# A change to a kernel

A Trainium2 kernel in Tile. Each change is traced through the code before it is run; then its result is given, and at the end why.

## The inputs

From the reference program:

~~~python
D_MODEL = 2048
BATCH = 1
SEQ = 256
DEPTH = 1
D_MIX = D_MODEL
C_CONV = D_MIX // 2
HEAD_DIM = 64
N_HEADS = (D_MIX - C_CONV) // HEAD_DIM
N_KV = 2
GROUP = N_HEADS // N_KV
ATTN_W = N_HEADS * HEAD_DIM
KV_W = N_KV * HEAD_DIM
CONV_WIDTH = 31
WINDOW = 128
BLOCK = 128
LN_EPS = 1e-5
NEG_INF = -1e30
DEEPNORM_ALPHA = (2 * DEPTH) ** 0.25
DEEPNORM_BETA = (8 * DEPTH) ** -0.25
SPLIT_SIZES = (C_CONV, C_CONV, C_CONV, ATTN_W, KV_W, KV_W, ATTN_W)
D_IN = sum(SPLIT_SIZES)
SPLIT_POINTS = tuple(int(p) for p in np.cumsum(SPLIT_SIZES)[:-1])
DEPTH_2 = 2
N_A_LAYERS = DEPTH_2 // 2
N_B_LAYERS = DEPTH_2 - N_A_LAYERS
HEAD_DIM_2 = 128
N_HEADS_2 = D_MODEL // HEAD_DIM_2
N_KV_A = 4
GROUP_A = N_HEADS_2 // N_KV_A
IDX_HEADS = 16
IDX_DIM = 64
INDEX_TOPK = 256
PLE_DIM = 256
ROPE_THETA = 10000.0
A_BLOCK = 64
B_BLOCK = 128
DN_ALPHA = (2 * DEPTH_2) ** 0.25
DN_BETA = (8 * DEPTH_2) ** -0.25
ATTN_W_2 = N_HEADS_2 * HEAD_DIM_2
KV_W_A = N_KV_A * HEAD_DIM_2
NEG_BIG = -1e30
def setup_inputs(seed=0):
    out = dict(first_inputs(seed))
    for name, value in second_inputs(seed + 1).items():
        if name != "x":
            out[name + "_2"] = value
    return out
def setup_inputs(seed=0):
    import zlib
    import numpy as np
    out = dict(_drawn_inputs(seed))
    spreads = {}
    factors = {'b_in': 8.0,
     'conv_b': 8.0,
     'conv_ln_g': 4.219,
     'conv_ln_b': 24.898,
     'sinks': 58.457,
     'b_out': 3.775,
     'ln_b': 3.309}
    for name, (base, spread) in spreads.items():
        noise = np.random.default_rng([zlib.crc32(name.encode()), seed]).standard_normal(out[name].shape)
        drawn = base * np.exp(spread * noise) if base else spread * noise
        out[name] = __import__('jax').numpy.asarray(drawn.astype(out[name].dtype))
    for name, factor in factors.items():
        out[name] = (out[name] * factor).astype(out[name].dtype)
    return out
~~~

## The kernel

This version passes the check below.

~~~python
import math
from collections import deque
from contextlib import ExitStack
import numpy as np
import concourse.bass as bass
import concourse.tile as tile
from concourse import mybir
from concourse._compat import with_exitstack
from concourse.masks import make_identity
F32 = mybir.dt.float32
F32R = mybir.dt.float32r
I32 = mybir.dt.int32
AF = mybir.ActivationFunctionType
ALU = mybir.AluOpType
AX = mybir.AxisListType
P = 128
S = 256
D = 2048
KT = D // P
NB = D // 512
EPS = 1e-5
ALPHA1 = 2.0 ** 0.25
ALPHA2 = math.sqrt(2.0)
TAPS = 31
CONV_RATE = 4
BIG = 1e30
THETA = 10000.0
KPG = 2
LOW = tuple(range(8))
HIGH = tuple(range(8, 16))
ALL = tuple(range(16))
def _c(start, n):
    return ((start, n),)
CV, CG, CT, QQ, KK, VV, AG = 0, 1024, 2048, 3072, 4096, 4224, 4352
def _pairs(base, j):
    return tuple(r for i in range(4 * j, 4 * j + 4) for r in ((base + 64 * i, 64), (base + 512 + 64 * i, 64)))
CHUNKS_1 = {
    **{f"vg{c}": ((CV + 256 * c, 256), (CG + 256 * c, 256)) for c in range(4)},
    "kv": _c(KK, 256),
    "q0": _pairs(QQ, 0),
    "ag0": _pairs(AG, 0),
    "q1": _pairs(QQ, 1),
    "ag1": _pairs(AG, 1),
    "cg0": _c(CT, 512),
    "cg1": _c(CT + 512, 512),
}
CHUNKS_1 = {key: (ranges, ALL) for key, ranges in CHUNKS_1.items()}
CHUNKS_O1 = {f"{h}{c}": (_c(512 * c, 512), k) for h, k in (("a", HIGH), ("c", LOW)) for c in range(4)}
QI, WI, KI = 5120, 6144, 6160
CHUNKS_2 = {
    "i0": (_c(QI, 384), ALL),
    "i1": (_c(QI + 384, 384), ALL),
    "i2": ((*_c(QI + 768, 256), (WI, 16), (KI, 64)), ALL),
    "k": (_c(2048, 512), ALL),
    "v": (_c(2560, 512), ALL),
    **{f"{n}{c}": (_c(o + 512 * c, 512), ALL) for c in range(4) for n, o in (("q", 0), ("g", 3072))},
}
CHUNKS_SQ = {f"{c}": (_c(512 * c, 512), ALL) for c in range(4)}
CHUNKS_PLE = {f"{c}": (_c(512 * c, 512), (0, 1)) for c in range(4)}
CHUNKS_KV = {f"{n}{c}": (_c(o + 512 * c, 512), ALL) for c in range(4) for n, o in (("k", 0), ("v", 2048))}
CHUNKS_QB = {f"{n}{c}": (_c(o + 512 * c, 512), ALL) for c in range(4) for n, o in (("q", 0), ("g", 2048))}
STREAMS = {
    "w_in": CHUNKS_1,
    "w_out": CHUNKS_O1,
    "w_in_a_2": CHUNKS_2,
    "w_out_a_2": CHUNKS_SQ,
    "w_ple0": CHUNKS_PLE,
    "w_gate0": CHUNKS_SQ,
    "w_kv_b_2": CHUNKS_KV,
    "w_q_b_2": CHUNKS_QB,
    "w_out_b_2": CHUNKS_SQ,
    "w_ple1": CHUNKS_PLE,
    "w_gate1": CHUNKS_SQ,
}
def _cols(ranges):
    return sum(n for _, n in ranges)
def _column_tiles(chunks):
    out, at = {}, 0
    for key, (ranges, _) in chunks.items():
        out[key] = at
        at += _cols(ranges) // P
    return out
def _offsets(chunks):
    out, at = {}, 0
    for key, (ranges, kts) in chunks.items():
        out[key] = at
        at += _cols(ranges) * P * len(kts)
    return out, at
class Side:
    def __init__(self):
        self.lanes = {}
    def add(self, gen, rate=1, lane="main"):
        self.lanes.setdefault(lane, deque()).append([gen, rate])
    def _step(self, q):
        gen, rate = q[0]
        for _ in range(rate):
            try:
                next(gen)
            except StopIteration:
                q.popleft()
                return
    def pump(self):
        for q in self.lanes.values():
            if q:
                self._step(q)
    def drain(self, lane=None):
        for name, q in self.lanes.items():
            while q and lane in (None, name):
                self._step(q)
@with_exitstack
def tile_net(ctx: ExitStack, tc: tile.TileContext, t: dict, out: bass.AP):
    nc = tc.nc
    ctx.enter_context(nc.allow_low_precision("operands split into exact parts"))
    const = ctx.enter_context(tc.tile_pool(name="const", bufs=1))
    units = ctx.enter_context(tc.tile_pool(name="units", bufs=30))
    half = ctx.enter_context(tc.tile_pool(name="half", bufs=11))
    wraw = ctx.enter_context(tc.tile_pool(name="wraw", bufs=4))
    whi = ctx.enter_context(tc.tile_pool(name="whi", bufs=4))
    wlo = ctx.enter_context(tc.tile_pool(name="wlo", bufs=4))
    small = ctx.enter_context(tc.tile_pool(name="small", bufs=4))
    acc = ctx.enter_context(tc.tile_pool(name="acc", bufs=4, space=bass.MemoryType.PSUM))
    aux = ctx.enter_context(tc.tile_pool(name="aux", bufs=4, space=bass.MemoryType.PSUM))
    side = Side()
    offsets = {name: _offsets(chunks)[0] for name, chunks in STREAMS.items()}
    count = [0]
    def uid(s):
        count[0] += 1
        return f"{s}_{count[0]}"
    def unit(shape=(P, 2, 512), dt=F32):
        return units.tile(list(shape), dt, tag="u", name=uid("u"))
    def short(shape=(P, 384), dt=F32):
        return half.tile(list(shape), dt, tag="h", name=uid("h"))
    def bank(name, n=512):
        return aux.tile([P, n], F32, tag="aux", name=uid(name))
    ident = const.tile([P, P], F32, name="ident")
    make_identity(nc, ident)
    identr = const.tile([P, P], F32R, name="identr")
    nc.vector.tensor_copy(identr, ident)
    eps = const.tile([P, 1], F32, name="eps")
    nc.vector.memset(eps, EPS)
    ones_mean = const.tile([P, P], F32, name="ones_mean")
    nc.vector.memset(ones_mean, 1.0 / 1024.0)
    mask1 = const.tile([P, 384], F32, name="mask1")
    nc.gpsimd.memset(mask1, 0.0)
    def keep(ap, base, cm, step, op, fill):
        nc.gpsimd.affine_select(
            out=ap, in_=ap, pattern=[[step, ap.shape[-1]]], compare_op=op, fill=fill, base=base,
            channel_multiplier=cm,
        )
    keep(mask1[:, 0:128], 0, 1, -1, ALU.is_ge, -BIG)
    keep(mask1[:, 128:256], 0, -1, 1, ALU.is_gt, -BIG)
    keep(mask1[:, 256:384], 0, 1, -1, ALU.is_ge, -BIG)
    mask2 = const.tile([P, 384], F32, name="mask2")
    nc.gpsimd.memset(mask2, -BIG)
    keep(mask2[:, 0:128], 0, 1, -1, ALU.is_ge, -2 * BIG)
    keep(mask2[:, 256:384], 0, 1, -1, ALU.is_ge, -2 * BIG)
    m3f = short((P, P))
    nc.gpsimd.memset(m3f, 0.0)
    keep(m3f, 0, -1, 1, ALU.is_gt, -BIG)
    mask3 = const.tile([P, P], F32R, name="mask3")
    nc.vector.tensor_copy(mask3, m3f)
    trif = short((P, P))
    nc.gpsimd.memset(trif, -1.0)
    negones = const.tile([P, P], F32R, name="negones")
    nc.vector.tensor_copy(negones, trif)
    keep(trif, 0, 1, -1, ALU.is_ge, 0.0)
    negtri = const.tile([P, P], F32R, name="negtri")
    nc.vector.tensor_copy(negtri, trif)
    def split_w(raw, n):
        hi = whi.tile([P, KPG * n], F32R, tag="hi", name=uid("whi"))
        lo = wlo.tile([P, KPG * n], F32R, tag="lo", name=uid("wlo"))
        nc.scalar.copy(hi, raw)
        nc.vector.tensor_tensor(lo, raw, hi.bitcast(F32), ALU.subtract)
        return hi, lo
    def granules(stream, key, events):
        ranges, kts = STREAMS[stream][key]
        n = _cols(ranges)
        src = t[stream]
        at = offsets[stream][key]
        for g in range(0, len(kts), KPG):
            if events and g in events:
                events[g]()
            raw = wraw.tile([P, KPG * n], F32, tag="raw", name=uid("raw"))
            nc.sync.dma_start(
                raw,
                bass.AP(tensor=src.tensor, offset=src.offset + at, ap=[[KPG * n, P], [1, KPG * n]]),
            )
            at += P * KPG * n
            hi, lo = split_w(raw, n)
            for j in range(KPG):
                ws = slice(j * n, (j + 1) * n)
                yield kts[g + j], g + j == 0, g + j == len(kts) - 1, hi[:, ws], lo[:, ws]
            side.pump()
    def gemm(stream, key, act, events=None):
        n = _cols(STREAMS[stream][key][0])
        ps = [acc.tile([P, 512], F32, tag="acc", name=uid("acc")) for _ in range(2)]
        for kt, first, last, wh, wl in granules(stream, key, events):
            for tt in range(2):
                ah, al = act(kt, slice(tt * P, (tt + 1) * P))
                o = ps[tt][:, :n]
                nc.tensor.matmul(o, ah, wh, start=first, stop=False)
                nc.tensor.matmul(o, ah, wl, start=False, stop=False)
                nc.tensor.matmul(o, al, wh, start=False, stop=last)
        return [p[:, :n] for p in ps]
    def gemm_T(stream, key, act):
        nf = _cols(STREAMS[stream][key][0]) // P
        ps = [acc.tile([P, 2, S], F32, tag="acc", name=uid("acc")) for _ in range(nf // 2)]
        for kt, first, last, wh, wl in granules(stream, key, None):
            ah, al = act(kt, slice(0, S))
            for f in range(nf):
                o = ps[f // 2][:, f % 2, :]
                fs = slice(f * P, (f + 1) * P)
                nc.tensor.matmul(o, wh[:, fs], ah, start=first and f % 2 == 0, stop=False)
                nc.tensor.matmul(o, wh[:, fs], al, start=False, stop=False)
                nc.tensor.matmul(o, wl[:, fs], ah, start=False, stop=last and f % 2 == 1)
        return ps
    class Act:
        def __init__(self, kts=ALL):
            quarters = sorted({kt // 4 for kt in kts})
            self.hi = {q: unit((P, 4, S), F32R) for q in quarters}
            self.lo = {q: unit((P, 4, S), F32R) for q in quarters}
        def __call__(self, kt, s):
            q, k = divmod(kt, 4)
            return self.hi[q][:, k, s], self.lo[q][:, k, s]
        def put(self, kt, n, src):
            q, k = divmod(kt, 4)
            hi, lo = self.hi[q][:, k:k + n, :], self.lo[q][:, k:k + n, :]
            nc.scalar.copy(hi, src)
            nc.vector.tensor_tensor(lo, src, hi.bitcast(F32), ALU.subtract)
    def transposes(blocks):
        pt = bank("pt")
        for i, b in enumerate(blocks):
            nc.tensor.transpose(pt[:, i * P:(i + 1) * P], b, ident)
        return pt
    def transpose_into(act, kt, nat, f0, n=2):
        blocks = [nat[:, tt, f0 + k * P:f0 + (k + 1) * P] for k in range(n) for tt in range(2)]
        pt = transposes(blocks)
        act.put(kt, n, pt[:, :n * S].rearrange("p (k s) -> p k s", k=n))
    def turn_T(dst, nat, blocks):
        for k in range(0, blocks, 2):
            m = min(2, blocks - k)
            pt = transposes([nat[:, tt, (k + i) * P:(k + i + 1) * P] for i in range(m) for tt in range(2)])
            nc.scalar.copy(dst[:, k:k + m, :], pt[:, :m * S].rearrange("p (k s) -> p k s", k=m))
    def row(src, at, n):
        r = short((P, n))
        nc.sync.dma_start(
            r, bass.AP(tensor=src.tensor, offset=src.offset + at, ap=[[0, P], [1, n]])
        )
        return r
    def rsqrt(out_, var, new):
        l, r, h = new(), new(), new()
        nc.scalar.activation(l, var, AF.Ln, bias=eps)
        nc.scalar.activation(r, l, AF.Exp, scale=-0.5)
        nc.vector.tensor_scalar(h, var, EPS, -0.5, ALU.add, ALU.mult)
        nc.vector.tensor_tensor(l, r, r, ALU.mult)
        nc.vector.tensor_tensor(l, l, h, ALU.mult)
        nc.vector.scalar_tensor_tensor(out_, l, 1.5, r, ALU.add, ALU.mult)
    class Norm:
        def __init__(self, z, g, b, at):
            self.z, self.g, self.b, self.at = z, g, b, at
            self.stats = [small.tile([P, NB, 6], F32, tag=f"st{tt}", name=uid("st"), bufs=1) for tt in range(2)]
        def stat(self, tt, c):
            nc.vector.bn_stats(self.stats[tt][:, c, :], self.z[c][:, tt, :])
        def rows(self):
            self.gr = [row(self.g, self.at + c * 512, 512) for c in range(2)]
            self.br = [row(self.b, self.at + c * 512, 512) for c in range(2)]
        def apply(self, act):
            mv, rs = [], []
            for tt in range(2):
                m = small.tile([P, 2], F32, tag=f"mv{tt}", name=uid("mv"), bufs=1)
                nc.vector.bn_aggr(m, self.stats[tt])
                r = small.tile([P, 1], F32, tag=f"rs{tt}", name=uid("rs"), bufs=1)
                rsqrt(r, m[:, 1:2], lambda: small.tile([P, 1], F32, tag="nt", name=uid("nt"), bufs=6))
                mv.append(m)
                rs.append(r)
            for c in range(NB):
                if c < 2:
                    g, b = self.gr[c], self.br[c]
                else:
                    g = row(self.g, self.at + c * 512, 512)
                    b = row(self.b, self.at + c * 512, 512)
                for tt in range(2):
                    zz = self.z[c][:, tt, :]
                    nc.vector.scalar_tensor_tensor(zz, zz, mv[tt][:, 0:1], g, ALU.subtract, ALU.mult)
                    nc.vector.scalar_tensor_tensor(zz, zz, rs[tt], b, ALU.mult, ALU.add)
                for k in range(0, 4, 2):
                    transpose_into(act, c * 4 + k, self.z[c], k * P)
    xact = Act()
    for q in range(4):
        raw = unit((P, 4, S))
        for k in range(0, 4, 2):
            nc.sync.dma_start(raw[:, k:k + 2, :], t["xT"][:, 4 * q + k:4 * q + k + 2, :])
            xact.put(4 * q + k, 2, raw[:, k:k + 2, :])
    convw = const.tile([P, 8, TAPS], F32, name="convw")
    nc.gpsimd.dma_start(convw, t["conv_w"])
    convp = const.tile([P, 3, 8], F32, name="convp")
    nc.gpsimd.dma_start(convp, t["conv_p"])
    sink = const.tile([P, 16], F32, name="sink")
    nc.gpsimd.dma_start(sink, bass.AP(tensor=t["sinks"].tensor, offset=t["sinks"].offset, ap=[[0, P], [1, 16]]))
    nsink = const.tile([P, 16], F32, name="nsink")
    nc.vector.tensor_scalar(nsink, sink, -1.0, None, ALU.mult)
    tiles1 = _column_tiles(CHUNKS_1)
    bias1 = const.tile([P, 42], F32, name="bias1")
    nc.gpsimd.dma_start(bias1, t["b_in"])
    def projected(key, out_, func, skip=0):
        ps = gemm_T("w_in", key, xact)
        for f in range(skip, 2 * len(ps)):
            b = tiles1[key] + f
            nc.scalar.activation(out_[:, f - skip, :], ps[f // 2][:, f % 2, :], func, bias=bias1[:, b:b + 1])
        return ps
    hT = [unit((P, 4, S)) for _ in range(2)]
    cacc = [unit((P, 4, S)) for _ in range(2)]
    def conv(ct):
        h, o = hT[ct // 4][:, ct % 4, :], cacc[ct // 4][:, ct % 4, :]
        for d in range(TAPS):
            w = convw[:, ct, TAPS - 1 - d:TAPS - d]
            if d == 0:
                nc.vector.tensor_scalar(o, h, w, convp[:, 0, ct:ct + 1], ALU.mult, ALU.add)
            else:
                nc.vector.scalar_tensor_tensor(o[:, d:], h[:, :S - d], w, o[:, d:], ALU.mult, ALU.add)
            yield
    def glu(c):
        sg = short((P, 2, S))
        ps = projected(f"vg{c}", sg, AF.Sigmoid, 2)
        for f in range(2):
            ct, b = 2 * c + f, tiles1[f"vg{c}"] + f
            nc.vector.scalar_tensor_tensor(
                hT[ct // 4][:, ct % 4, :], ps[0][:, f, :], bias1[:, b:b + 1], sg[:, f, :], ALU.add, ALU.mult
            )
            side.add(conv(ct), CONV_RATE, "conv")
    QUERIES = (slice(0, 128), slice(128, 384))
    def soften(heads, mask, scale):
        n = len(heads)
        sc = unit((P, n, 384))
        negm = small.tile([P, n, 2], F32, tag="negm", name=uid("negm"))
        den = small.tile([P, n, 2], F32, tag="den", name=uid("den"))
        for i, (q, k, h) in enumerate(heads):
            ps = bank("s", 384)
            nc.tensor.matmul(ps[:, 0:128], q[:, 0:128], k[:, 0:128], start=True, stop=True)
            nc.tensor.matmul(ps[:, 128:384], q[:, 128:256], k, start=True, stop=True)
            for tt, cs in enumerate(QUERIES):
                nc.vector.tensor_tensor_reduce(
                    sc[:, i, cs], ps[:, cs], mask[:, cs], -scale, 3e38 if h is None else nsink[:, h:h + 1],
                    ALU.add, ALU.min, negm[:, i, tt:tt + 1],
                )
        yield
        es = small.tile([P, n, 2], F32, tag="es", name=uid("es"))
        for i, (q, k, h) in enumerate(heads):
            for tt, cs in enumerate(QUERIES):
                nc.scalar.activation(
                    sc[:, i, cs], sc[:, i, cs], AF.Exp, bias=negm[:, i, tt:tt + 1], scale=-1.0,
                    accum_out=den[:, i, tt:tt + 1],
                )
            if h is not None:
                nc.scalar.activation(es[:, i, :], negm[:, i, :], AF.Exp, bias=sink[:, h:h + 1])
        if heads[0][2] is not None:
            nc.vector.tensor_tensor(den, den, es, ALU.add)
        nc.vector.reciprocal(den, den)
        for i in range(n):
            for tt, cs in enumerate(QUERIES):
                nc.vector.tensor_scalar(sc[:, i, cs], sc[:, i, cs], den[:, i, tt:tt + 1], None, ALU.mult)
        yield
        out_ = []
        for i in range(n):
            pt = bank("pT", 384)
            for b in range(3):
                nc.tensor.transpose(pt[:, b * P:(b + 1) * P], sc[:, i, b * P:(b + 1) * P], ident)
            pb = short()
            nc.scalar.copy(pb, pt)
            out_.append(pb)
        yield out_
    def weigh(o, v, p, first=True, last=True):
        nc.tensor.matmul(o, v[0], p[:, 0:256], start=first, stop=False)
        nc.tensor.matmul(o[:, 128:256], v[1], p[:, 256:384], start=False, stop=last)
    def gate_into(act, kt, n, o, gate):
        y = short((P, n, S))
        nc.vector.tensor_tensor(y, o, gate, ALU.mult)
        act.put(kt, n, y)
    yact = Act(HIGH)
    qT = [unit((P, 4, S)) for _ in range(2)]
    kvT = short((P, 2, S))
    v1 = short((P, 2, P))
    sagT = {}
    def attn1(i):
        rows = (slice(0, 64), slice(64, 128))
        gen = soften([(qT[i // 4][r, i % 4, :], kvT[r, 0, :], 8 * j + i) for j, r in enumerate(rows)], mask1, 0.125)
        for probs in gen:
            yield
        while i // 4 not in sagT:
            yield
        po = bank("o1", S)
        for r, p in zip(rows, probs):
            weigh(po[r, :], [v1[:, tt, r] for tt in range(2)], p)
        gate_into(yact, 8 + i, 1, po.rearrange("p (k s) -> p k s", k=1), sagT[i // 4][:, i % 4:i % 4 + 1, :])
        yield
    cgT = [unit((P, 4, S)) for _ in range(2)]
    def conv_norm():
        pm = bank("cm", S)
        for ct in range(8):
            nc.tensor.matmul(pm, ones_mean, cacc[ct // 4][:, ct % 4, :], start=ct == 0, stop=ct == 7)
        mean = short((P, S))
        nc.scalar.copy(mean, pm)
        yield
        pv = bank("cv", S)
        for ct in range(8):
            o = cacc[ct // 4][:, ct % 4, :]
            nc.vector.tensor_tensor(o, o, mean, ALU.subtract)
            sq = short((P, S))
            nc.scalar.activation(sq, o, AF.Square)
            nc.tensor.matmul(pv, ones_mean, sq, start=ct == 0, stop=ct == 7)
            if ct % 4 == 3:
                yield
        var = short((P, S))
        nc.scalar.copy(var, pv)
        rs = short((P, S))
        rsqrt(rs, var, lambda: short((P, S)))
        yield
        for ct in range(8):
            o = cacc[ct // 4][:, ct % 4, :]
            nc.vector.tensor_tensor(o, o, rs, ALU.mult)
            nc.scalar.activation(o, o, AF.Silu, bias=convp[:, 2, ct:ct + 1], scale=convp[:, 1, ct:ct + 1])
            nc.vector.tensor_tensor(o, o, cgT[ct // 4][:, ct % 4, :], ALU.mult)
            cact.put(ct, 1, cacc[ct // 4][:, ct % 4:ct % 4 + 1, :])
            if ct % 2:
                yield
    def residual(c):
        for tt in range(2):
            nc.sync.dma_start(z[c][:, tt, :], t["x"][tt * P:(tt + 1) * P, c * 512:(c + 1) * 512])
        br = row(t["b_out"], c * 512, 512)
        for tt in range(2):
            zz = z[c][:, tt, :]
            nc.vector.scalar_tensor_tensor(zz, zz, ALPHA1, br, ALU.mult, ALU.add)
    z = {}
    glu(0)
    glu(1)
    glu(2)
    glu(3)
    projected("kv", kvT, AF.Identity)
    pt = transposes([kvT[:, 1, tt * P:(tt + 1) * P] for tt in range(2)])
    nc.scalar.copy(v1, pt[:, :S].rearrange("p (k s) -> p k s", k=2))
    for j in range(2):
        projected(f"q{j}", qT[j], AF.Identity)
        for i in range(4 * j, 4 * j + 4):
            side.add(attn1(i), 1, "ab"[i % 2])
        sag = unit((P, 4, S))
        projected(f"ag{j}", sag, AF.Silu)
        sagT[j] = sag
    for j in range(2):
        projected(f"cg{j}", cgT[j], AF.Silu)
    cact = Act(LOW)
    side.add(conv_norm(), 1, "conv")
    def y1(kt, s):
        return cact(kt, s) if kt < 8 else yact(kt, s)
    side.drain("a")
    side.drain("b")
    for c in range(NB):
        z[c] = unit()
        residual(c)
        ps = gemm("w_out", f"a{c}", y1)
        for tt in range(2):
            nc.vector.tensor_tensor(z[c][:, tt, :], z[c][:, tt, :], ps[tt], ALU.add)
    side.drain()
    ln = Norm(z, t["ln_g"], t["ln_b"], 0)
    for c in range(NB):
        ps = gemm("w_out", f"c{c}", y1)
        for tt in range(2):
            nc.vector.tensor_tensor(z[c][:, tt, :], z[c][:, tt, :], ps[tt], ALU.add)
            ln.stat(tt, c)
    class Ple:
        def __init__(self, i):
            self.i = i
            raw = short((P, 2, S))
            nc.sync.dma_start(raw, t["pT"][i])
            self.hi = short((P, 2, S), F32R)
            self.lo = short((P, 2, S), F32R)
            nc.scalar.copy(self.hi, raw)
            nc.vector.tensor_tensor(self.lo, raw, self.hi.bitcast(F32), ALU.subtract)
            self.o = {}
        def act(self, kt, s):
            return self.hi[:, kt, s], self.lo[:, kt, s]
        def chunk(self, c):
            ps = gemm(f"w_ple{self.i}", str(c), self.act)
            self.o[c] = unit()
            for tt in range(2):
                nc.scalar.copy(self.o[c][:, tt, :], ps[tt])
    def block_end(i, yact, w_out, pre, final):
        ln = Norm(z, t["ln_g_2"], t["ln_b_2"], i * D)
        for c in range(NB):
            ps = gemm(w_out, str(c), yact, {12: side.drain} if c == 0 else None)
            if c == NB - 1:
                ln.rows()
            for tt in range(2):
                nc.vector.scalar_tensor_tensor(z[c][:, tt, :], z[c][:, tt, :], ALPHA2, ps[tt], ALU.mult, ALU.add)
                ln.stat(tt, c)
        for c in pre:
            ple[i].chunk(c)
        nact = Act()
        ln.apply(nact)
        xn = None if final else Act()
        for c in range(NB):
            cs = slice(c * 512, (c + 1) * 512)
            ps = gemm(f"w_gate{i}", str(c), nact)
            for tt in range(2):
                sg = short((P, 512))
                zz = z[c][:, tt, :]
                nc.scalar.activation(sg, ps[tt], AF.Sigmoid)
                nc.vector.tensor_tensor(sg, sg, ple[i].o[c][:, tt, :], ALU.mult)
                nc.vector.tensor_tensor(zz, zz, sg, ALU.add)
                if final:
                    nc.sync.dma_start(out[tt * P:(tt + 1) * P, cs], zz)
            if not final:
                for k in range(0, 4, 2):
                    transpose_into(xn, c * 4 + k, z[c], k * P)
        return xn
    ple = {}
    ple[0] = Ple(0)
    ln.rows()
    ple[0].chunk(0)
    ple[0].chunk(1)
    posi = const.tile([P, 2], I32, name="posi")
    nc.gpsimd.dma_start(posi, t["pos"])
    posf = const.tile([P, 2], F32, name="posf")
    nc.vector.tensor_copy(posf, posi)
    inv = short((P, 64))
    nc.gpsimd.dma_start(inv, t["inv"])
    ang = short((P, 2, 64))
    turn = short((P, 2, 64))
    for tt in range(2):
        nc.vector.tensor_scalar(ang[:, tt, :], inv, posf[:, tt:tt + 1], None, ALU.mult)
    MAGIC = 12582912.0
    nc.vector.tensor_scalar(turn, ang, 1.0 / (2 * math.pi), MAGIC, ALU.mult, ALU.add)
    nc.vector.tensor_scalar(turn, turn, MAGIC, None, ALU.subtract)
    C1 = 6.28125
    C2 = round((2 * math.pi - C1) * 2 ** 20) / 2 ** 20
    C3 = 2 * math.pi - C1 - C2
    for cc in (C1, C2, C3):
        nc.vector.scalar_tensor_tensor(ang, turn, -cc, ang, ALU.mult, ALU.add)
    LIM = 3.1415925
    nc.vector.tensor_scalar(ang, ang, -LIM, LIM, ALU.max, ALU.min)
    cos = const.tile([P, 2, 64], F32, name="cos")
    sin = const.tile([P, 2, 2, 64], F32, name="sin")
    halfpi = const.tile([P, 1], F32, name="halfpi")
    nc.vector.memset(halfpi, math.pi / 2)
    nc.scalar.activation(sin[:, :, 1, :], ang, AF.Sin)
    nc.scalar.activation(turn, ang, AF.Abs)
    nc.scalar.activation(cos, turn, AF.Sin, bias=halfpi, scale=-1.0)
    nc.vector.tensor_scalar(sin[:, :, 0, :], sin[:, :, 1, :], -1.0, None, ALU.mult)
    cosi = const.tile([P, 2, 32], F32, name="cosi")
    sini = const.tile([P, 2, 2, 32], F32, name="sini")
    nc.vector.tensor_copy(cosi, cos[:, :, 0:64:2])
    nc.vector.tensor_copy(sini, sin[:, :, :, 0:64:2])
    def rope(dst, src, tt, heads, hd):
        cs, sn = (cos, sin) if hd == 64 else (cosi, sini)
        x = src.rearrange("p (h r d) -> p h r d", r=2, d=hd)
        o = dst.rearrange("p (h r d) -> p h r d", r=2, d=hd)
        w = short((P, heads, 2, hd))
        nc.vector.tensor_tensor(
            o, x, cs[:, tt, :].unsqueeze(1).unsqueeze(1).broadcast_to([P, heads, 2, hd]), ALU.mult
        )
        for r in range(2):
            nc.vector.tensor_tensor(
                w[:, :, r, :], x[:, :, 1 - r, :],
                sn[:, tt, r, :].unsqueeze(1).broadcast_to([P, heads, hd]), ALU.mult,
            )
        nc.vector.tensor_tensor(o, o, w, ALU.add)
    xact = Act()
    ln.apply(xact)
    qiT = [unit((P, 3, S)), unit((P, 3, S)), unit((P, 2, S))]
    kiT = const.tile([P, S], F32, name="kiT")
    wi = const.tile([P, 2, 16], F32, name="wi")
    idx, work, bias2 = short(), short(), short()
    for c, heads in ((0, 6), (1, 6), (2, 4)):
        ps = gemm("w_in_a_2", f"i{c}", xact)
        nat = unit((P, 2, heads * 64))
        for tt in range(2):
            rope(nat[:, tt, :], ps[tt][:, :heads * 64], tt, heads, 32)
        turn_T(qiT[c], nat, heads // 2)
        if c == 2:
            kd = short((P, 2, 128))
            for tt in range(2):
                nc.vector.tensor_scalar(wi[:, tt, :], ps[tt][:, 256:272], 1.0 / 32.0, None, ALU.mult)
                rope(kd[:, tt, 0:64], ps[tt][:, 272:336], tt, 1, 32)
                nc.vector.tensor_copy(kd[:, tt, 64:128], kd[:, tt, 0:64])
            pt = transposes([kd[:, tt, :] for tt in range(2)])
            nc.scalar.copy(kiT, pt[:, :S])
    def index():
        for h in range(16):
            rows = slice(64 * (h % 2), 64 * (h % 2) + 64)
            ps = bank("ix", 384)
            qh = qiT[h // 2 // 3][:, h // 2 % 3, :]
            nc.tensor.matmul(ps[:, 0:128], qh[rows, 0:128], kiT[rows, 0:128], start=True, stop=True)
            nc.tensor.matmul(ps[:, 128:384], qh[rows, 128:256], kiT[rows, :], start=True, stop=True)
            r = short()
            nc.scalar.activation(r, ps, AF.Relu)
            for tt, cs in ((0, slice(0, 128)), (1, slice(128, 384))):
                w = wi[:, tt, h:h + 1]
                if h == 0:
                    nc.vector.tensor_scalar(idx[:, cs], r[:, cs], w, None, ALU.mult)
                else:
                    nc.vector.scalar_tensor_tensor(idx[:, cs], r[:, cs], w, idx[:, cs], ALU.mult, ALU.add)
            if h % 2:
                yield
        keep(idx[:, 0:128], 0, 1, -1, ALU.is_ge, -BIG)
        keep(idx[:, 256:384], 0, 1, -1, ALU.is_ge, -BIG)
        nc.vector.tensor_copy(work, idx)
        for r in range(8):
            for cs in (slice(0, 128), slice(128, 384)):
                m8 = small.tile([P, 8], F32, tag="m8", name=uid("m8"))
                nc.vector.max(m8, work[:, cs])
                nc.vector.match_replace(out=work[:, cs], in_to_replace=m8, in_values=work[:, cs], imm_value=-3e38)
            if r % 2:
                yield
        nc.vector.tensor_tensor(work, work, idx, ALU.not_equal)
        nc.vector.scalar_tensor_tensor(bias2, work, BIG, mask2, ALU.mult, ALU.add)
        yield
    side.add(index())
    kT2 = unit((P, 4, S))
    ps = gemm("w_in_a_2", "k", xact)
    nat = unit()
    for tt in range(2):
        rope(nat[:, tt, :], ps[tt], tt, 4, 64)
    turn_T(kT2, nat, 4)
    v2 = unit()
    ps = gemm("w_in_a_2", "v", xact)
    for tt in range(2):
        nc.scalar.copy(v2[:, tt, :], ps[tt])
    yact = Act()
    SCALE2 = 128.0 ** -0.5
    def attn2(qT2, c, heads, sgT):
        gen = soften([(qT2[:, h, :], kT2[:, c, :], None) for h in heads], bias2, SCALE2)
        for probs in gen:
            yield
        while c not in sgT:
            yield
        po = bank("o2").rearrange("p (k s) -> p k s", k=2)
        for i, p in enumerate(probs):
            weigh(po[:, i, :], [v2[:, tt, c * P:(c + 1) * P] for tt in range(2)], p, i == 0, i == 1)
        gate_into(yact, 4 * c + heads[0], 2, po, sgT[c][:, heads[0]:heads[0] + 2, :])
        yield
    def silu_chunk(stream, key, act):
        ps = gemm_T(stream, key, act)
        sg = unit((P, 4, S))
        for f in range(2):
            nc.scalar.activation(sg[:, 2 * f:2 * f + 2, :], ps[f], AF.Silu)
        return sg
    sgT = {}
    for c in range(4):
        ps = gemm("w_in_a_2", f"q{c}", xact)
        nat = unit()
        for tt in range(2):
            rope(nat[:, tt, :], ps[tt], tt, 4, 64)
        qT2 = unit((P, 4, S))
        turn_T(qT2, nat, 4)
        side.add(attn2(qT2, c, (0, 1), sgT), 1, "a")
        side.add(attn2(qT2, c, (2, 3), sgT), 1, "b")
        sgT[c] = silu_chunk("w_in_a_2", f"g{c}", xact)
    xact = block_end(0, yact, "w_out_a_2", (2, 3), False)
    yact = Act()
    def attn3(qT3, kT3, c, heads, v3, sgT):
        zs, ws = [], []
        for h in heads:
            zz = bank("z", 384)
            nc.tensor.matmul(zz[:, 0:256], kT3[:, h, 0:128], qT3[:, h, :], start=True, stop=False)
            nc.tensor.matmul(zz[:, 256:384], kT3[:, h, 128:256], qT3[:, h, 128:256], start=False, stop=False)
            nc.tensor.matmul(zz[:, 0:128], identr, mask3, start=False, stop=False)
            nc.tensor.matmul(zz[:, 256:384], identr, mask3, start=False, stop=True)
            e, sp = short(), short()
            sh, sl = short(dt=F32R), short(dt=F32R)
            nc.scalar.activation(e, zz, AF.Abs)
            nc.scalar.activation(e, e, AF.Exp, scale=-1.0)
            nc.scalar.activation(e, e, AF.Ln, bias=1.0)
            nc.vector.scalar_tensor_tensor(sp, zz, 0.0, e, ALU.max, ALU.add)
            nc.scalar.copy(sh, sp)
            nc.vector.tensor_tensor(sl, sp, sh.bitcast(F32), ALU.subtract)
            zs.append((zz, sh, sl))
            yield
        for zz, sh, sl in zs:
            for j, s in enumerate((sh, sl)):
                nc.tensor.matmul(zz, negtri, s, start=False, stop=False, skip_group_check=True)
                nc.tensor.matmul(zz[:, 128:256], negones, s[:, 256:384], start=False, stop=j == 1, skip_group_check=True)
            w = short()
            nc.scalar.activation(w, zz, AF.Exp)
            ws.append(w)
            yield
        while c not in sgT:
            yield
        po = bank("o3").rearrange("p (k s) -> p k s", k=2)
        for i, (h, w) in enumerate(zip(heads, ws)):
            weigh(po[:, i, :], [v3[c][:, tt, h * P:(h + 1) * P] for tt in range(2)], w, i == 0, i == 1)
        gate_into(yact, 4 * c + heads[0], 2, po, sgT[c][:, heads[0]:heads[0] + 2, :])
        yield
    sgT, v3 = {}, {}
    for c in range(4):
        kq = []
        for stream, name in (("w_kv_b_2", "k"), ("w_q_b_2", "q")):
            ps = gemm_T(stream, f"{name}{c}", xact)
            dst = unit((P, 4, S))
            for f in range(2):
                if name == "q":
                    nc.scalar.activation(dst[:, 2 * f:2 * f + 2, :], ps[f], AF.Copy, scale=SCALE2)
                else:
                    nc.scalar.copy(dst[:, 2 * f:2 * f + 2, :], ps[f])
            kq.append(dst)
        side.add(attn3(kq[1], kq[0], c, (0, 1), v3, sgT), 1, "a")
        side.add(attn3(kq[1], kq[0], c, (2, 3), v3, sgT), 1, "b")
        ps = gemm("w_kv_b_2", f"v{c}", xact)
        vv = unit()
        for tt in range(2):
            nc.scalar.copy(vv[:, tt, :], ps[tt])
        v3[c] = vv
        sgT[c] = silu_chunk("w_q_b_2", f"g{c}", xact)
    ple[1] = Ple(1)
    block_end(1, yact, "w_out_b_2", range(4), True)
def _pack(w, chunks):
    parts = []
    for ranges, kts in chunks.values():
        n = _cols(ranges)
        a = np.concatenate([w[:, s:s + m] for s, m in ranges], axis=1) if len(ranges) > 1 else w[:, ranges[0][0]:ranges[0][0] + n]
        a = a.reshape(-1, P, n)[list(kts)]
        a = a.reshape(len(kts) // KPG, KPG, P, n).transpose(0, 2, 1, 3)
        parts.append(np.ascontiguousarray(a).reshape(-1))
    return np.concatenate(parts)
def _y_rows():
    return np.concatenate([np.arange(1024)] + [
        np.arange(1024 + 64 * h, 1088 + 64 * h) for i in range(8) for h in (i, 8 + i)
    ])
def _layout(i):
    i = {k: np.asarray(v) for k, v in i.items()}
    mats = {
        "w_in": i["w_in"][0],
        "w_out": i["w_out"][0][_y_rows()],
        "w_in_a_2": i["w_in_a_2"][0],
        "w_out_a_2": i["w_out_a_2"][0],
        "w_ple0": i["w_ple_2"][0],
        "w_ple1": i["w_ple_2"][1],
        "w_gate0": i["w_ple_gate_2"][0],
        "w_gate1": i["w_ple_gate_2"][1],
        "w_kv_b_2": i["w_kv_b_2"],
        "w_q_b_2": i["w_q_b_2"][0],
        "w_out_b_2": i["w_out_b_2"][0],
    }
    a = {name: _pack(mats[name], chunks) for name, chunks in STREAMS.items()}
    a["x"] = i["x"][0]
    a["xT"] = i["x"][0].T.reshape(KT, P, S).transpose(1, 0, 2)
    a["pT"] = i["p_2"][:, 0].transpose(0, 2, 1).reshape(2, 2, P, S).transpose(0, 2, 1, 3)
    a["conv_w"] = i["conv_w"][0].T.reshape(8, P, TAPS).transpose(1, 0, 2)
    a["conv_p"] = np.stack([i[n][0].reshape(8, P).T for n in ("conv_b", "conv_ln_g", "conv_ln_b")], axis=1)
    b = i["b_in"][0]
    a["b_in"] = np.concatenate([b[s:s + n] for r, _ in CHUNKS_1.values() for s, n in r]).reshape(-1, P).T
    for n in ("sinks", "b_out", "ln_g", "ln_b"):
        a[n] = i[n][0]
    a["ln_g_2"] = i["ln_g_2"].reshape(-1)
    a["ln_b_2"] = i["ln_b_2"].reshape(-1)
    a["pos"] = i["positions_2"][0].reshape(2, P).T
    a["inv"] = np.tile((THETA ** (-np.arange(64) / 64)).astype(np.float32), (P, 1))
    return {k: np.ascontiguousarray(v) for k, v in a.items()}
def kernel(**inputs):
    import concourse.bacc as bacc
    from concourse.bass_utils import run_bass_kernel_spmd
    arrays = _layout(inputs)
    nc = bacc.Bacc("TRN2", target_bir_lowering=False, num_devices=1)
    t = {
        n: nc.dram_tensor(f"in_{n}", a.shape, mybir.dt.from_np(a.dtype), kind="ExternalInput").ap()
        for n, a in arrays.items()
    }
    out = nc.dram_tensor("out", (S, D), F32, kind="ExternalOutput").ap()
    with tile.TileContext(nc) as tc:
        tile_net(tc, t, out)
    r = run_bass_kernel_spmd(nc, [{f"in_{n}": a for n, a in arrays.items()}], core_ids=[0])
    return r.results[0]["out"].reshape(1, S, D)
~~~

## The check

Each version is built for the chip and then run in the instruction-level simulator with its race detector on. The run must end, and the outputs must be finite and agree with the reference within bounds. A version can fail by a data race, a semaphore race, a deadlock, NaN or inf, wrong values, a read of memory that it has not written, or a refusal by the build. The simulator fills memory that was never written with NaN and refuses most reads of bytes that still belong to an earlier tile. Tile gives a tile its slot at its first write; tiles of one tag take their slots in the order in which the code first writes them, while other ready work may be reordered; a deadlock over slots is found when the kernel is built.

## Change 1, to the kernel above

~~~diff
--- before.py
+++ after.py
@@ -22,7 +22,7 @@
 ALPHA1 = 2.0 ** 0.25
 ALPHA2 = math.sqrt(2.0)
 TAPS = 31
-CONV_RATE = 4
+CONV_RATE = 3
 BIG = 1e30
 THETA = 10000.0
 KPG = 2
@@ -89,6 +89,7 @@
 class Side:
     def __init__(self):
         self.lanes = {}
+        self.tick = 0
     def add(self, gen, rate=1, lane="main"):
         self.lanes.setdefault(lane, deque()).append([gen, rate])
     def _step(self, q):
@@ -100,8 +101,9 @@
                 q.popleft()
                 return
     def pump(self):
-        for q in self.lanes.values():
-            if q:
+        self.tick += 1
+        for name, q in self.lanes.items():
+            if q and (name == "conv" or (self.tick % 2 == 0) == (name == "a")):
                 self._step(q)
     def drain(self, lane=None):
         for name, q in self.lanes.items():
~~~

### Trace

1. The diff, hunk by hunk.
- `CONV_RATE` 4 to 3: fewer conv taps per pump, touching `hT`, `cacc`, `convw`.
- `Side.__init__` gains `self.tick = 0`, a Python integer.
- `pump` raises `tick` and steps "conv" on every tick, "a" on even ticks, and every other lane on odd ticks. This moves the trace order of `attn1`, `index`, `attn2`, `attn3` and their tiles in tags "u", "h", "aux". `drain` is untouched. No new chip instruction or operand appears.

2. Conv rate. A `conv` generator has 31 yields, so 32 `next` calls end it: 8 pumps at rate 4, 11 at rate 3. Eight of them need 88 pumps. After `glu(0)` come vg1 to vg3 (24), kv (8), q0/ag0/q1/ag1 (32) and cg0/cg1 (16), 80 in all. So seven convs end and the eighth is three pumps in when `side.add(conv_norm(), 1, "conv")` runs. Could `conv_norm` read unfinished `cacc`? The lane is one deque and `_step` takes `q[0]`, so `conv_norm` follows the last tap. The a-chunks give 4 × 4 = 16 pumps, and the bare `side.drain()` precedes `gemm("w_out", f"c{c}", y1)`, the first reader of `cact`. Closed.

3. Longer life of `hT`. Units live in the a-chunks: `hT` 1, `cacc` 2, `cgT` 2, `yact` 4, `cact` 4, `z` up to 4, which is 17 of 30, since `xact` is last read in cg1. No slot wait arises from these.

4. `attn1` on half rate. `side.drain("a")` and `side.drain("b")` run after both `sagT` entries exist and before any a-chunk reads `yact`. At most two `probs` pairs, `kvT`, `v1` and a `y` hold "h" slots, 7 of 11. Closed.

5. Lane "main". `side.add(index())` uses the default lane. On odd ticks the test `(self.tick % 2 == 0) == (name == "a")` is `False == False`, so main steps; on even ticks it does not. Steps needed by `index`: 8 (one per two heads), then 4 (one per two of the eight `nc.vector.max` rounds); the thirteenth writes `nc.vector.scalar_tensor_tensor(bias2, work, BIG, mask2, ALU.mult, ALU.add)`. Is `bias2` written before its first reader?

6. Ticks by hand. vg 32, kv 8, q/ag 32, cg 16: 88. w_out a and c: 120. Two PLE chunks of one granule each: 122. i0, i1, i2: 146. `index` is added here. Chunks k, v, q0 give 8 pumps each: ticks 147 to 170. Odd ticks among them: 147, 149, …, 169, which is 12. The twelfth step ends at the yield for `r = 7`, so `bias2` is still unwritten. Under the earlier pump, 16 pumps in k and v sufficed for the 13 steps.

7. After q0 the code adds `attn2(qT2, c, (0, 1), sgT)` to "a" and `(2, 3)` to "b", then `silu_chunk` pumps. Tick 171 is odd: "b" and "main" step. The dict order is insertion order: "conv" in `glu(0)`, then "a", "b" in the q loop, then "main". So "b" steps first. Its `soften` runs `nc.vector.tensor_tensor_reduce(sc[:, i, cs], ps[:, cs], mask[:, cs], ...)` with `mask` being `bias2`, four times, before main's thirteenth step writes it later in the same tick.

8. Does another line write `bias2` earlier? `idx, work, bias2 = short(), short(), short()` only makes tiles; a slot comes at the first write, which is in `index`. No `drain` lies between `side.add(index())` and tick 171. Dependencies follow the traced order, so the later write becomes a write after the read and cannot supply the read. The read is of a tile never written.

9. Remaining places. `attn2` for later chunks: each lane gets 8 steps per 16 pumps against six needed, one of them after `sgT[c]` appears, so c = 0 to 2 land during the next q chunk; c = 3 is covered by `{12: side.drain}` before kt 12. `attn3`: steps 1 to 4 fall in v and g; c = 2 gates during k3/q3, so kt 8 to 11 are ready. Its score banks are at most two per lane, 4 of 4 in "aux", and a lane's own are released before its `po`. No further fault appears there.

10. Weighing. The conv, `attn1` and `attn3` pacing closes by FIFO or drain. The `bias2` read is fixed by Python's trace order, hence certain on every schedule. Heads 2 and 3 of chunk 0 use a mask nobody has written; NaN would only be a consequence of that read. The forecast is failure by a read of unwritten memory.

Verdict before the run: it reads memory that it has not written, or goes out of bounds (chance of passing: 3 in 100).

### Result

The version read memory that it had not written, or went out of bounds.

~~~text
RuntimeError: Attempt to read data for sbuf tensor h_616_4380 (id: 552) accessed memory that's potentially conflicting with
  - h_780_5204 (line 134, id: 686)
~~~

## Trying a fix

Steps 6 to 8 found this fault. Counting `uid` calls makes h_616 `bias2`; h_780 is `index`'s `r` for head 11, likely the owner of the bytes read. The repair must trace `index`'s thirteenth step before the first `attn2` step that reads `bias2`; draining "main" before the adds does so.

~~~diff
--- before.py
+++ after.py
@@ -654,4 +654,5 @@
         qT2 = unit((P, 4, S))
         turn_T(qT2, nat, 4)
+        side.drain("main")
         side.add(attn2(qT2, c, (0, 1), sgT), 1, "a")
         side.add(attn2(qT2, c, (2, 3), sgT), 1, "b")
~~~

The drain traces the write of `bias2` before either `attn2` generator exists, whatever the tick parity, so every mask read follows it. Later passes find "main" empty. The longer life of `idx` and `work` adds little: with two `Ple` parts, `bias2` and a rope scratch, about five of eleven "h" slots are held. Four held probabilities and a gated product come later, near nine. The slower lanes in `attn3` were hidden until now; four score banks just fit "aux". Chance of passing: 91 in 100.

The patched version passed the check.

The run confirms that draining "main" before the `attn2` adds cures the read of `bias2`. It was in the simulator, not on a chip. The patch only moves the tracing of `index`'s thirteenth step to before the pumps of the first g chunk; both halves of the change stay. The pump line still halves "main", a second place to mend. In the forecast, "about five" is low: two `Ple` parts, `idx`, `work`, `bias2` and a rope scratch are six tiles.

## Why change 1 failed

The deciding rule, from the code and the check's statement, is that a tile must be written in trace order before it is read; a write traced later is ordered after the read. Before the change `pump` stepped every lane: k and v alone gave 16 pumps, enough for the 13 steps before any `attn2` was added. A chip would be harmed too: by the code the scores would take a mask not yet computed (not run).

The trace in hindsight. Steps 5 to 8 decided it; the counts of 12 steps before the tick numbered 171 and 13 needed recount correctly, as does "b" before "main". Step 9 holds two slips. "one of them after `sgT[c]` appears" is false: four of the six steps fall in the g chunk, so two follow, the gating step and the one that ends the generator. "steps 1 to 4 fall in v and g" is false: v has 8 pumps, four per lane, so they all fall in v. Step 10 is also too broad where it says that the `attn3` pacing "closes by FIFO or drain": for c = 0 to 2 it closes by the count of pumps, and only c = 3 has the drain before kt 12. None of these affects the finding, and the patched version passed with the pacing of `attn2` and `attn3` unaltered.

To carry over. When a change slows or alternates a cooperative Python scheduler, count each generator's steps against its pumps and drains up to the first traced reader of what it writes, including lanes caught by the default branch of the new condition.
